# A change to a kernel

A Trainium2 kernel in Tile for eight cores. Each change is traced through the code before it is run; then its result is given, and at the end why.

## The inputs

From the reference program:

~~~python
D_MODEL = 1024
BATCH = 1
SEQ = 256
DEPTH = 2
HEAD_DIM = 64
Q_BLOCK = 128
A_HEADS = 4
A_QK = A_HEADS * 2 * HEAD_DIM
A_V = A_HEADS * 2 * HEAD_DIM
B_HEADS = 8
B_W = B_HEADS * HEAD_DIM
GRID_W = 64
NA_ROWS_MAX = 8
NA_COLS = 16
C_HEADS = 8
C_W = C_HEADS * HEAD_DIM
C_CONFIGS = ((128, 1), (512, 4), (2048, 16))
T5_BUCKETS = 32
T5_MAX_DIST = 1024
T5_HEADS = A_HEADS + C_HEADS
D_FF = 2816
N_BRANCH = 3
IN_SPLITS = [A_QK, A_QK, A_V, B_W, B_W, B_W, C_W, C_W, C_W]
IN_COLS = sum(IN_SPLITS) + N_BRANCH * D_MODEL
EPS = 1e-6
kernel_name = "hybrid_gated_diff_na_dilated_encoder"
_drawn_inputs = setup_float32
def setup_float32(seed: int = 0) -> dict:
    key = jax.random.key(0)
    ks = jax.random.split(key, 26)
    nrm = lambda k, shape, s: jax.random.normal(k, shape, jnp.float32) * s
    gain = lambda k, shape: 1.0 + 0.05 * jax.random.normal(k, shape, jnp.float32)
    D = D_MODEL
    return {
        "x": nrm(ks[0], (BATCH, SEQ, D), 1.0),
        "g_ff1": gain(ks[1], (DEPTH, D)),
        "w1_ff1": nrm(ks[2], (DEPTH, D, D_FF), D ** -0.5),
        "w3_ff1": nrm(ks[3], (DEPTH, D, D_FF), D ** -0.5),
        "w2_ff1": nrm(ks[4], (DEPTH, D_FF, D), D_FF ** -0.5),
        "g_mix": gain(ks[5], (DEPTH, D)),
        "w_in": nrm(ks[6], (DEPTH, D, IN_COLS), D ** -0.5),
        "lam_q1": nrm(ks[7], (DEPTH, HEAD_DIM), 0.1),
        "lam_k1": nrm(ks[8], (DEPTH, HEAD_DIM), 0.1),
        "lam_q2": nrm(ks[9], (DEPTH, HEAD_DIM), 0.1),
        "lam_k2": nrm(ks[10], (DEPTH, HEAD_DIM), 0.1),
        "subln_g": gain(ks[11], (DEPTH, 2 * HEAD_DIM)),
        "na_rpb": nrm(ks[12], (DEPTH, B_HEADS, 2 * NA_ROWS_MAX - 1, 2 * NA_COLS - 1), 0.5),
        "t5_table": nrm(ks[13], (T5_BUCKETS, T5_HEADS), 0.5),
        "w_br_a": nrm(ks[14], (DEPTH, A_V, D), A_V ** -0.5),
        "w_br_b": nrm(ks[15], (DEPTH, B_W, D), B_W ** -0.5),
        "w_br_c": nrm(ks[16], (DEPTH, C_W, D), C_W ** -0.5),
        "w_o": nrm(ks[17], (DEPTH, D, D), D ** -0.5),
        "g_ff2": gain(ks[18], (DEPTH, D)),
        "w1_ff2": nrm(ks[19], (DEPTH, D, D_FF), D ** -0.5),
        "w3_ff2": nrm(ks[20], (DEPTH, D, D_FF), D ** -0.5),
        "w2_ff2": nrm(ks[21], (DEPTH, D_FF, D), D_FF ** -0.5),
        "g_final": gain(ks[22], (D,)),
    }
def setup_float32(seed=0):
    import zlib
    import numpy as np
    out = dict(_drawn_inputs(seed))
    spreads = {}
    factors = {'lam_q2': 5.341}
    for name, (base, spread) in spreads.items():
        noise = np.random.default_rng([zlib.crc32(name.encode()), seed]).standard_normal(out[name].shape)
        drawn = base * np.exp(spread * noise) if base else spread * noise
        out[name] = __import__('jax').numpy.asarray(drawn.astype(out[name].dtype))
    for name, factor in factors.items():
        out[name] = (out[name] * factor).astype(out[name].dtype)
    return out
def setup_inputs():
    return {k: jnp.asarray(v).astype(jnp.bfloat16) for k, v in setup_float32(0).items()}
~~~

## The kernel

This version passes the check below. Parts that the changes do not touch are left out, as marked.

~~~python
import math
from contextlib import ExitStack
import ml_dtypes
import numpy as np
import concourse.bass as bass
from concourse import mybir
BF = mybir.dt.bfloat16
F32 = mybir.dt.float32
I32 = mybir.dt.int32
ALU = mybir.AluOpType
ACT = mybir.ActivationFunctionType
AX = mybir.AxisListType
GROUPS = [list(range(8))]
NEG = -1.0e30
EPS = 1e-6
MAGIC = 1597463007
CORES = ("core_a", "core_b", "hbm")
def input_shard_spec():
    cols = (None, None, CORES)
    rows = (None, CORES, None)
    return {
        "w1_ff1": cols, "w3_ff1": cols, "w2_ff1": rows,
        "w1_ff2": cols, "w3_ff2": cols, "w2_ff2": rows,
        "w_o": rows,
        "g_mix": (None, CORES), "g_ff2": (None, CORES),
    }
def t5_buckets(rel):
    rel = np.asarray(rel)
    n = np.abs(rel)
    nf = np.maximum(n, 1).astype(np.float32)
    large = 8 + (np.log(nf / np.float32(8)) / np.float32(math.log(1024 / 8)) * np.float32(8)).astype(np.int32)
    large = np.minimum(large, 15)
    return np.where(rel > 0, 16, 0) + np.where(n < 8, n, large)
def constants():
    parts, at = [], {}
    def put(name, a):
        full = np.zeros((128, a.shape[1]), np.float32)
        full[: a.shape[0]] = a
        at[name] = (sum(p.shape[1] for p in parts), a.shape[1])
        parts.append(full)
    eye = np.eye(128, dtype=np.float32)
# ... lines 42 to 54 left out
    mult = (np.abs(rel) <= 64) * 1 + (rel % 4 == 0) * 1 + (rel % 16 == 0) * 1
    logc = np.where(mult > 0, np.log(np.maximum(mult, 1)), NEG).astype(np.float32)
    hi = logc.astype(ml_dtypes.bfloat16).astype(np.float32)
    hot = (t5_buckets(rel)[None] == np.arange(32)[:, None]).astype(np.float32)
    hot = np.concatenate([hot, hi[None], (logc - hi)[None]], 0)
    return np.concatenate(parts, 1).astype(ml_dtypes.bfloat16), at, hot.astype(ml_dtypes.bfloat16)
def kernel(tc, ins, outs):
    nc = tc.nc
    out = outs[0]
    V, S, T = nc.vector, nc.scalar, nc.tensor
    table, at, hot_np = constants()
    table_d = nc.inline_tensor(table, name="ctab")
    hot_d = nc.inline_tensor(hot_np, name="chot")
    with ExitStack() as st:
        wp = st.enter_context(tc.sbuf_pool(name="weights", bufs=1))
        ap = st.enter_context(tc.sbuf_pool(name="acts", bufs=1))
        rp = st.enter_context(tc.sbuf_pool(name="rot", bufs=2))
        r1 = st.enter_context(tc.sbuf_pool(name="half", bufs=1))
        pm = st.enter_context(tc.psum_pool(name="pm", bufs=3))
        py = st.enter_context(tc.psum_pool(name="py", bufs=2))
        px = st.enter_context(tc.psum_pool(name="px", bufs=3))
        dp = st.enter_context(tc.tile_pool(name="dram", bufs=1, space=bass.MemoryType.DRAM))
# ... lines 77 to 79 left out
        def bank(pool=pm, tag="mm"):
            return pool.tile([128, 512], F32, name=tag)
        x_nat = [r1.tile([128, 8, 128], BF, name=f"ball{t}")[:].rearrange("p k r -> p (k r)") for t in range(2)]
        grow = ap.tile([1, 1024], BF, name="grow")
        S.dma_start(out=grow[:], in_=ins["g_ff1"][0:1, :])
        for t in range(2):
            nc.sync.dma_start(out=x_nat[t], in_=ins["x"][0, 128 * t:128 * t + 128, :])
        ctab = ap.tile([128, table.shape[1]], BF, name="ctab")
        eye = ap.tile([128, 128], BF, name="eye")
        S.dma_start(out=eye[:], in_=table_d[:, 0:128])
        small = nc.gpsimd.dma_start
        pidp = nc.gpsimd.partition_id()
        hot = ap.tile([34, 512], BF, name="hot")
        S.dma_start(out=hot[:], in_=hot_d[:, :])
        tab2 = ap.tile([34, 2], BF, name="tab2")
        V.memset(tab2[:, 0:1], 0.0)
        V.memset(tab2[:, 1:2], 1.0)
        small(out=tab2[0:32, 0:1], in_=ins["t5_table"][:, bass.ds(pidp // 2, 1)])
        small(out=tab2[0:32, 1:2], in_=ins["t5_table"][:, bass.ds(pidp + 4, 1)])
        def const(name, p=128):
            if name == "eye":
                return eye[0:p, :]
            o, n = at[name]
            return ctab[0:p, o:o + n]
        throttled = []
        def load(dst, src, throttle=True):
            i = nc.sync.dma_start(out=dst, in_=src)
            if throttle and len(throttled) >= 3:
                tc.add_manual_dep(i.ins, throttled[-3].ins.name, mybir.DependencyInfo(mybir.DependencyClass.Sync, mybir.DependencyReason.DATA), reason="few loads in flight")
            throttled.append(i)
            return i
        W, zeroed = {}, []
        def load_ff(name, l, first=False):
            w1 = wp.tile([128, 8, 352], BF, name=f"w1_{name}{l}")
            w3 = wp.tile([128, 8, 352], BF, name=f"w3_{name}{l}")
            w2 = wp.tile([128, 3, 1024], BF, name=f"w2_{name}{l}")
            s1 = ins[f"w1_{name}"][l].rearrange("(k p) f -> p k f", p=128)
            s3 = ins[f"w3_{name}"][l].rearrange("(k p) f -> p k f", p=128)
            for q in range(2):
                ks = slice(4 * q, 4 * q + 4)
                load(w1[:, ks, :], s1[:, ks, :], not first)
                load(w3[:, ks, :], s3[:, ks, :], not first)
            s2 = ins[f"w2_{name}"][l]
            load(w2[:, 0:2, :], s2[0:256, :].rearrange("(c p) d -> p c d", p=128), not first)
            load(w2[0:96, 2, :], s2[256:352, :], not first)
            W[name, l] = (w1, w3, w2)
        def load_mix(l):
            w = wp.tile([128, 8, 1152], BF, name=f"win{l}")
            src = ins["w_in"][l].rearrange("(k p) c -> p k c", p=128)
            wv = w[:, :, 0:768].rearrange("p k (t c) -> p k t c", t=3)
            ha = pid // 2
            for t in (1, 0, 2):
                load(wv[:, :, t, 0:128], src[:, :, bass.ds(ha * 128 + 512 * t, 128)])
                load(wv[:, :, t, 128:192], src[:, :, bass.ds(pid * 64 + 1536 + 512 * t, 64)])
                load(wv[:, :, t, 192:256], src[:, :, bass.ds(pid * 64 + 3072 + 512 * t, 64)])
            for n in range(3):
                load(w[:, :, 768 + 128 * n:896 + 128 * n], src[:, :, bass.ds(pid * 128 + 4608 + 1024 * n, 128)])
            wa = wp.tile([128, 4, 128], BF, name=f"wa{l}")
            wb = wp.tile([128, 8, 128], BF, name=f"wb{l}")
            zeroed.append(wb[64:128, :, :])
            load(wb[0:64, :, :], ins["w_br_b"][l, :, bass.ds(pid * 128, 128)].rearrange("(h p) d -> p h d", p=64))
            wc = wp.tile([128, 8, 128], BF, name=f"wc{l}")
            zeroed.append(wc[0:64, :, :])
            load(wc[64:128, :, :], ins["w_br_c"][l, :, bass.ds(pid * 128, 128)].rearrange("(h p) d -> p h d", p=64))
            load(wa[:], ins["w_br_a"][l, :, bass.ds(pid * 128, 128)].rearrange("(h p) d -> p h d", p=128))
            wo = wp.tile([128, 1024], BF, name=f"wo{l}")
            load(wo[:], ins["w_o"][l])
            W["mix", l] = (w, wa, wb, wc, wo)
        load_ff("ff1", 0, first=True)
        fhl = ap.tile([2, 2, 512], BF, name="fhl")
        fd = dp.tile([4, 512], BF, name="fd")
        x_own = ap.tile([128, 2, 128], BF, name="x_own")
        gown = ap.tile([128, 8], BF, name="gown")
        lam_in = ap.tile([128, 2, 4, 64], BF, name="lam_in")
        bias_b = ap.tile([128, 2, 2, 4, 64], BF, name="bias_b")
        bias_a = ap.tile([64, 2, 256], BF, name="bias_a")
        bias_c = ap.tile([128, 2, 2, 256], BF, name="bias_c")
        gfin = ap.tile([128, 128], BF, name="gfin")
        GI = {("mix", 0): 0, ("mix", 1): 1, ("ff2", 0): 2, ("ff2", 1): 3, ("ff1", 1): 4}
        def small_loads():
            small(out=gown[:, 0:2], in_=ins["g_mix"][:, :].rearrange("l p -> p l"))
            small(out=gown[:, 4:5], in_=ins["g_ff1"][1, bass.ds(pidp * 128, 128)].unsqueeze(1))
            small(out=x_own[:], in_=ins["x"][0, :, bass.ds(pidp * 128, 128)].rearrange("(t p) d -> p t d", p=128))
            small(out=gown[:, 2:4], in_=ins["g_ff2"][:, :].rearrange("l p -> p l"))
            small(out=gown[:, 5:7], in_=ins["subln_g"][:, :].rearrange("l p -> p l"))
            small(out=ctab[:], in_=table_d[:, :])
            small(out=fd[:].rearrange("(a b) f -> a b f", a=2), in_=fhl[:])
            src = fd[0:1, bass.ds((1 - pidp % 2) * 64, 256)]
            small(out=bias_a[:], in_=bass.AP(tensor=src.tensor, offset=src.offset, ap=[[1, 64], [128, 2], [1, 256]]))
            fda = fd[:]
            for b in range(2):
                small(out=bias_c[:, :, b, :], in_=bass.AP(tensor=fda.tensor, offset=fda.offset + (2 + b) * 512, ap=[[1, 128], [128, 2], [1, 256]]))
            rpb = ins["na_rpb"]
            for half in range(2):
                for P in range(2):
                    src = rpb[0].flatten()[bass.ds(pidp * 465 + (6 - 2 * half + P) * 31 - 48, 1)]
                    for l in range(2):
                        small(out=bias_b[64 * P:64 * P + 64, l, half, :, :], in_=bass.AP(tensor=src.tensor, offset=src.offset + 3720 * l, ap=[[1, 64], [31, 4], [1, 64]]))
            for i, nm in enumerate(("lam_q1", "lam_k1", "lam_q2", "lam_k2")):
                small(out=lam_in[:, :, i, :], in_=ins[nm][:, :].partition_broadcast(128))
            gf = ins["g_final"]
            small(out=gfin[:], in_=bass.AP(tensor=gf[:].tensor, offset=gf[:].offset, ap=[[0, 16], [128, 8], [1, 128]]))
        ones = ap.tile([128, 128], BF, name="ones")
        V.memset(ones[:], 1.0)
        def rsqrt_cols(v, rows=128):
            y = rp.tile([128, 1], F32, name="rs_y")[0:rows]
            t = rp.tile([128, 1], F32, name="rs_t")[0:rows]
            V.tensor_scalar(y.bitcast(I32), v.bitcast(I32), -0.5, float(MAGIC), op0=ALU.mult, op1=ALU.add)
            for i in range(2):
                V.tensor_scalar(t, y, v, y, op0=ALU.mult, op1=ALU.mult)
                V.tensor_scalar(t, t, -0.5, 1.5, op0=ALU.mult, op1=ALU.add)
                if i == 0:
                    V.tensor_tensor(y, t, y, op=ALU.mult)
            return y, t
        def mean_eps(total, n):
            v = rp.tile([128, 1], F32, name="rs_v")
            V.tensor_scalar(v[:], total, 1.0 / n, EPS, op0=ALU.mult, op1=ALU.add)
            return v[:]
        class Norm:
            pass
        def row_scales(nm, v, column=False):
            y, t = rsqrt_cols(v)
            dg = rp.tile([128, 128], BF, name="diag")
            V.tensor_scalar(dg[:], const("eye"), y, t, op0=ALU.mult, op1=ALU.mult)
            bp = bank(px, "x")
            T.matmul(bp[:, 0:128], ones[:], dg[:], start=True, stop=True)
            bc = rp.tile([128, 128], F32, name="bc")
            S.copy(bc[:], bp[:, 0:128])
            nm.bc = bc
            if column:
                nm.rs = rp.tile([128, 1], F32, name="rs")
                V.tensor_tensor(nm.rs[:], y, t, op=ALU.mult)
        N = [Norm(), Norm()]
        gb = [bank(py, "y"), bank(py, "y")]
        for q in range(2):
            T.matmul(gb[q][:], ones[0:1, :], grow[:, 512 * q:512 * q + 512], start=True, stop=True)
        for t in range(2):
            h = rp.tile([128, 8, 128], BF, name=f"xall{t}")
            xg0 = rp.tile([128, 8, 128], BF, name=f"ya{t}")[:].rearrange("p k r -> p (k r)")
            for q in range(2):
                V.tensor_tensor(xg0[:, 512 * q:512 * q + 512], x_nat[t][:, 512 * q:512 * q + 512], gb[q][:], op=ALU.mult)
                b = bank()
                for k in range(4):
                    T.matmul(b[:, 128 * k:128 * k + 128], xg0[:, 512 * q + 128 * k:512 * q + 128 * k + 128], const("eye"), start=k == 0, stop=k == 3)
                S.copy(h[:, 4 * q:4 * q + 4, :].rearrange("p k r -> p (k r)"), b[:])
            N[t].x = h
            if t == 0:
                fps = bank(px, "x")
                T.matmul(fps[0:2, :], tab2[:], hot[:], start=True, stop=True)
                V.tensor_copy(fhl[:, 0, :], fps[0:2, :])
                V.tensor_tensor(fhl[:, 1, :], fps[0:2, :], fhl[:, 0, :], op=ALU.subtract)
                small_loads()
        for t in range(2):
            ssq = rp.tile([128, 1], F32, name="ssq")
            junk = r1.tile([128, 8, 128], BF, name=f"y{t}")[:].rearrange("p k r -> p (k r)")
            S.activation(junk, x_nat[t], ACT.Square, accum_out=ssq[:])
            N[t].ssq = ssq
        load_mix(0)
        load_ff("ff2", 0)
        load_ff("ff1", 1)
        load_mix(1)
        load_ff("ff2", 1)
        xres = [ap.tile([128, 128], F32, name=f"xres{t}") for t in range(2)]
        gvec = ap.tile([128, 8], F32, name="gvec")
        gscale = ap.tile([128, 8], F32, name="gscale")
        def own_residual():
            V.tensor_copy(gvec[:, 0:7], gown[:, 0:7])
            b = bank(px, "x")
            for t in range(2):
                T.matmul(b[:, 128 * t:128 * t + 128], x_own[:, t, :], const("eye"), start=t == 0, stop=t == 1)
            for t in range(2):
                V.tensor_copy(xres[t][:], b[:, 128 * t:128 * t + 128])
        coef = ap.tile([128, 2], F32, name="coef")
        gsub = ap.tile([128, 2], F32, name="gsub")
        def tables():
            bb = bias_b[:].rearrange("p l h r k -> p (l h r) k")
            V.tensor_tensor(bb, bb, const("keep").unsqueeze(1).to_broadcast([128, 16, 64]), op=ALU.mult)
            V.tensor_tensor(bb, bb, const("drop").unsqueeze(1).to_broadcast([128, 16, 64]), op=ALU.add)
            V.tensor_scalar(sel[:, bass.ds(pidv * 128, 128)], const("eye"), 4.0, None, op0=ALU.mult)
            for l in range(2):
                lam_init = 0.8 - 0.6 * math.exp(-0.3 * l)
                pr = ap.tile([128, 2, 64], F32, name=f"lampr{l}")
                sm = ap.tile([128, 4], F32, name=f"lamsm{l}")
                V.tensor_tensor(pr[:], lam_in[:, l, 0:4:2, :], lam_in[:, l, 1:4:2, :], op=ALU.mult)
                V.reduce_sum(sm[:, 0:2], pr[:], axis=AX.X)
                S.activation(sm[:, 2:4], sm[:, 0:2], ACT.Exp)
                V.memset(coef[:, l:l + 1], 1.0)
                V.tensor_scalar(coef[64:128, l:l + 1], sm[64:128, 3:4], sm[64:128, 2:3], -lam_init, op0=ALU.subtract, op1=ALU.add)
                V.tensor_scalar(gsub[:, l:l + 1], gvec[:, 5 + l:6 + l], 1.0 - lam_init, None, op0=ALU.mult)
        class Exchange:
            def __init__(self, scale, gcol):
                self.scale, self.gcol = scale, gcol
                self.ya = [rp.tile([128, 8, 128], BF, name=f"ya{t}") for t in range(2)]
                self.xall = [rp.tile([128, 8, 128], BF, name=f"xall{t}") for t in range(2)]
                self.sall = [rp.tile([128, 8, 1], F32, name=f"sall{t}") for t in range(2)]
                outs = [z[:] for t in range(2) for z in (self.ya[t], self.xall[t], self.sall[t])]
                self.ctx = tc.collective(replica_groups=GROUPS, shared_outs=outs, sems=6)
                self.cc = self.ctx.__enter__()
            def send(self, t, y):
                cc = self.cc
                inc = cc.remote_dma_broadcast_einops(self.ya[t][:], y[:], remote_sem=cc.sems[t], rearrange="R p S f -> S p R f")
                cc.wait_inc(cc.sems[t], inc, acquire=[self.ya[t][:]])
            def sum(self, t):
                cc = self.cc
                b = bank(px, "x")
                for r in range(8):
                    T.matmul(b[:, 0:128], const("eye"), self.ya[t][:, r, :], start=r == 0, stop=r == 7)
                V.scalar_tensor_tensor(xres[t][:], b[:, 0:128], self.scale, xres[t][:], op0=ALU.mult, op1=ALU.add)
                xg = r1.tile([128, 128], BF, name=f"xg{t}")
                V.tensor_scalar(xg[:], xres[t][:], gvec[:, self.gcol:self.gcol + 1], None, op0=ALU.mult)
                sq = r1.tile([128, 128], BF, name=f"sq{t}")
                S.activation(sq[:], xres[t][:], ACT.Square)
                inc = cc.remote_dma_broadcast_einops(self.xall[t][:], xg[:], remote_sem=cc.sems[2 + t], repeat="R p f -> S p R f")
                cc.wait_inc(cc.sems[2 + t], inc, acquire=[self.xall[t][:]])
                N[t] = Norm()
                N[t].x, N[t].sq = self.xall[t], sq
            def stat(self, t):
                cc = self.cc
                sp = bank(px, "x")
                T.matmul(sp[:, 0:1], N[t].sq[:], ones[:, 0:1], start=True, stop=True)
                ss = r1.tile([128, 1], F32, name=f"ss{t}")
                V.tensor_copy(ss[:], sp[:, 0:1])
                inc = cc.remote_dma_broadcast_einops(self.sall[t][:], ss[:], remote_sem=cc.sems[4 + t], repeat="R p f -> S p R f")
                cc.wait_inc(cc.sems[4 + t], inc, acquire=[self.sall[t][:]])
            def close(self):
                self.ctx.__exit__(None, None, None)
            def scales(self, t, column=False):
                j = rp.tile([128, 8], F32, name="rs_j")
                v = rp.tile([128, 1], F32, name="rs_v")
                V.tensor_scalar(j[:], self.sall[t][:, :, 0], 1.0 / 1024, EPS / 8, op0=ALU.mult, op1=ALU.add, accum_out=v[:])
                row_scales(N[t], v[:], column)
        FC = (128, 128, 96)
        def ff(name, l, t, hooks={}, last=False, kparts=1):
            run = lambda k: [f() for f in hooks.get(k, ())]
            w1, w3, w2 = W[name, l]
            h = N[t].x
            bs = [bank() for c in range(3)]
            gs = []
            def up(c, j, k0, k1):
                n = FC[c]
                for k in range(k0, k1):
                    T.matmul(bs[c][0:n, 128 * j:128 * j + 128], (w1, w3)[j][:, k, 128 * c:128 * c + n], h[:, k, :], start=(k == 0 and j == 0), stop=(k == 7 and j == 1))
            def act(c):
                n = FC[c]
                s = rp.tile([128, 2, 128], BF, name="s")
                V.tensor_tensor(s[0:n], bs[c][0:n, 0:256].rearrange("p (a r) -> p a r", a=2), N[t].bc[0:n].unsqueeze(1).to_broadcast([n, 2, 128]), op=ALU.mult)
                th = rp.tile([128, 128], F32, name="th")
                S.activation(th[0:n], s[0:n, 0, :], ACT.Tanh, scale=0.5)
                u = rp.tile([128, 128], BF, name="u")
                V.tensor_tensor(u[0:n], s[0:n, 0, :], s[0:n, 1, :], op=ALU.mult)
                g = rp.tile([128, 128], BF, name=f"g{c}")
                V.scalar_tensor_tensor(g[0:n], th[0:n], 1.0, u[0:n], op0=ALU.add, op1=ALU.mult)
                gs.append(g)
            if kparts > 1:
                for c in range(3):
                    for j in range(2):
                        up(c, j, 0, 4)
            k0 = 0 if kparts == 1 else 4
            ys = [bank(py, "y"), bank(py, "y")]
            if last:
                xb = rp.tile([128, 128], BF, name="xb")
                V.tensor_copy(xb[:], xres[t][:])
                for q in range(2):
                    T.matmul(ys[q][:], xb[:], sel[:, 512 * q:512 * q + 512], start=True, stop=False)
            for j in range(2):
                up(0, j, k0, 8)
            run("up0")
            for j in range(2):
                up(1, j, k0, 8)
            run("up1")
            act(0)
            up(2, 0, k0, 8)
            run("mid")
            act(1)
            up(2, 1, k0, 8)
            run("up2")
            act(2)
            if not last:
                for c in range(3):
                    for j in range(8):
                        T.matmul(ys[j // 4][:, 128 * (j % 4):128 * (j % 4) + 128], w2[0:FC[c], c, 128 * j:128 * j + 128], gs[c][0:FC[c], :], start=(c == 0 and j % 4 == 0), stop=(c == 2 and j % 4 == 3))
            else:
                for c in range(3):
                    for q in range(2):
                        T.matmul(ys[q][:], gs[c][0:FC[c], :], w2[0:FC[c], c, 512 * q:512 * q + 512], start=False, stop=c == 2)
            run("down")
            return evac_y(ys, t)
        def evac_y(ys, t):
            y = r1.tile([128, 8, 128], BF, name=f"y{t}")
            S.copy(y[:, 0:4, :].rearrange("p k r -> p (k r)"), ys[0][:])
            V.tensor_copy(y[:, 4:8, :].rearrange("p k r -> p (k r)"), ys[1][:])
            return y
        qa = ap.tile([128, 2, 128], BF, name="qa")
        qb = ap.tile([128, 2, 128], BF, name="qb")
        qc = ap.tile([128, 2, 128], BF, name="qc")
        vt = ap.tile([128, 2, 384], BF, name="vt")
        kt = ap.tile([128, 2, 256], BF, name="kt")
        sel = ap.tile([128, 1024], BF, name="sel")
        for z in zeroed[0:2] + [qa[:], qb[:], qc[:], vt[:]] + zeroed[2:4] + [sel[:]]:
            nc.gpsimd.memset(z, 0.0)
        def qkv(l, t, hooks):
            w = W["mix", l][0]
            h = N[t].x
            b = bank()
            order = (256, 384, 0, 128)
            for i, c0 in enumerate(order):
                for k in range(8):
                    T.matmul(b[:, c0:c0 + 128], w[:, k, c0:c0 + 128], h[:, k, :], start=(i == 0 and k == 0), stop=(i == 3 and k == 7))
            hooks[0]()
            bv = bank()
            for k in range(8):
                T.matmul(bv[:, 0:256], h[:, k, :], w[:, k, 512:768], start=k == 0, stop=k == 7)
            hooks[1]()
            bc, rs = N[t].bc, N[t].rs
            V.tensor_tensor(kt[:, :, 128 * t:128 * t + 128], b[:, 256:512].rearrange("p (a r) -> p a r", a=2), bc[:].unsqueeze(1).to_broadcast([128, 2, 128]), op=ALU.mult)
            par = pidv % 2
            for m in range(2):
                ps = slice(64 * m, 64 * m + 64)
                V.scalar_tensor_tensor(qa[ps, t, 64 * m:64 * m + 64], b[ps, bass.ds(par * 64, 64)], 0.125, bc[ps, bass.ds(par * 64, 64)], op0=ALU.mult, op1=ALU.mult)
            V.scalar_tensor_tensor(qb[0:64, t, :], b[0:64, 128:256], 0.125, bc[0:64], op0=ALU.mult, op1=ALU.mult)
            V.scalar_tensor_tensor(qc[64:128, t, :], b[64:128, 128:256], 0.125, bc[64:128], op0=ALU.mult, op1=ALU.mult)
            S.activation(vt[:, t, 0:192], bv[:, 0:192], ACT.Copy, scale=rs[:, 0:1])
            S.activation(vt[:, t, 320:384], bv[:, 192:256], ACT.Copy, scale=rs[:, 0:1])
        def gates(l, t):
            w = W["mix", l][0]
            h = N[t].x
            b = bank()
            for n in range(3):
                for k in range(8):
                    T.matmul(b[:, 128 * n:128 * n + 128], w[:, k, 768 + 128 * n:896 + 128 * n], h[:, k, :], start=(n == 0 and k == 0), stop=(n == 2 and k == 7))
            return b
        def gates_act(t, b):
            z = r1.tile([128, 3, 128], BF, name=f"z{t}")
            V.tensor_tensor(z[:], b[:, 0:384].rearrange("p (n r) -> p n r", n=3), N[t].bc[:].unsqueeze(1).to_broadcast([128, 3, 128]), op=ALU.mult)
            tg = r1.tile([128, 384], F32, name=f"tg{t}")
            S.activation(tg[:], z[:].rearrange("p n r -> p (n r)"), ACT.Tanh, scale=0.5)
            return tg
        def scores_a(l, t):
            b = bank()
            T.matmul(b[:, 0:256], const("flip2", 64), bias_a[:, 1 - t, :], start=True, stop=False)
            T.matmul(b[:, 0:256], qa[:, t, :], kt[:, 0, :], start=False, stop=True)
            return b
        def scores_bc(l, t):
            b = bank(py, "y")
            T.matmul(b[:, 0:256], const("flip"), bias_b[:, l, t, :, :].rearrange("p r k -> p (r k)"), start=True, stop=False)
            T.matmul(b[:, 256:512], const("flip"), bias_c[:, 1 - t, 0, :], start=False, stop=False)
            T.matmul(b[:, 256:512], const("flip"), bias_c[:, 1 - t, 1, :], start=False, stop=False)
            T.matmul(b[:, 0:256], qb[:, t, :], kt[:, 1, :], start=False, stop=False)
            T.matmul(b[:, 256:512], qc[:, t, :], kt[:, 1, :], start=False, stop=True)
            return b
        def row_max(b, n, name):
            mx = rp.tile([128, 2], F32, name="mx" + name)
            V.reduce_max(mx[:, 0:n], b[:, 0:256 * n].rearrange("p (a k) -> p a k", a=n), axis=AX.X)
            nm = rp.tile([128, 2], F32, name="nm" + name)
            V.tensor_scalar(nm[:, 0:n], mx[:, 0:n], -1.0, None, op0=ALU.mult)
            return nm
        def exps(b, nm, n, name):
            p = rp.tile([128, n, 256], BF, name="p" + name)
            den = rp.tile([128, 2], F32, name="den" + name)
            for i in range(n):
                S.activation(p[:, i, :], b[:, 256 * i:256 * i + 256], ACT.Exp, bias=nm[:, i:i + 1], scale=1.0, accum_out=den[:, i:i + 1])
            return p, den
        def inverse(den, n, name):
            rd = rp.tile([128, 2], F32, name="rd" + name)
            V.reciprocal(rd[:, 0:n], den[:, 0:n])
            return rd
        def turn_a(l, p, den):
            rd = inverse(den, 1, "a")
            da = rp.tile([128, 64], BF, name="da")
            V.tensor_scalar(da[:], const("eye2"), rd[:, 0:1], coef[:, l:l + 1], op0=ALU.mult, op1=ALU.mult)
            b = bank()
            for kh in range(2):
                T.matmul(b[:, 64 * kh:64 * kh + 64], p[:, 0, 128 * kh:128 * kh + 128], da[:], start=kh == 0, stop=kh == 1)
            return b
        def turn_bc(p, den):
            rd = inverse(den, 2, "b")
            db = rp.tile([128, 2, 128], BF, name="db")
            for i in range(2):
                V.tensor_scalar(db[:, i, :], const("eye"), rd[:, i:i + 1], None, op0=ALU.mult)
# ... lines 459 to 462 left out
            sb = rp.tile([128, 512], BF, name="sb")
            S.copy(sb[:], pt[:])
            return sb
        def values_bc(t, sb):
            ob = bank(px, "x")
            for kh in range(2):
                for i in range(2):
                    T.matmul(ob[:, 0:128], vt[:, kh, 128 + 128 * i:256 + 128 * i], sb[:, 256 * kh + 128 * i:256 * kh + 128 * i + 128], start=(kh == 0 and i == 0), stop=(kh == 1 and i == 1))
            o = r1.tile([128, 128], BF, name=f"obc{t}")
            S.copy(o[:], ob[:, 0:128])
            return o
        def values_a(turned):
            sa = rp.tile([128, 2, 2, 64], BF, name="sa")
# ... lines 476 to 480 left out
            on = rp.tile([128, 128], BF, name="on")
            sq = rp.tile([128, 128], BF, name="sqa")
            ss = rp.tile([128, 1], F32, name="ssa")
# ... lines 484 to 486 left out
        def norm_a(l, on, ss):
            y, t = rsqrt_cols(mean_eps(ss[:], 128))
            dg = rp.tile([128, 128], BF, name="dga")
            V.tensor_scalar(dg[:], const("eye"), y, t, op0=ALU.mult, op1=ALU.mult)
            bt = bank(px, "x")
            T.matmul(bt[:, 0:128], on[:], dg[:], start=True, stop=True)
            o = r1.tile([128, 128], BF, name="oa")
            V.tensor_scalar(o[:], bt[:, 0:128], gsub[:, l:l + 1], None, op0=ALU.mult)
            return o
        def merge(l, t, oa, obc, tg):
            _, wa, wb, wc, wo = W["mix", l]
            b = bank()
            for i, w in enumerate((wb, wc)):
                for h in range(8):
                    T.matmul(b[:, 128 + 128 * i:256 + 128 * i], w[:, h, :], obc[:, h, :], start=(i == 0 and h == 0), stop=False)
            yield
            for h in range(4):
                T.matmul(b[:, 0:128], wa[:, h, :], oa[:, 2 * h:2 * h + 2, 64 * t:64 * t + 64], start=False, stop=h == 3)
            gm = rp.tile([128, 384], F32, name="gm")
            V.scalar_tensor_tensor(gm[:], tg[:], 1.0, b[:, 0:384], op0=ALU.add, op1=ALU.mult)
            m1 = rp.tile([128, 128], F32, name="m1")
            m = rp.tile([128, 128], BF, name="m")
            V.tensor_tensor(m1[:], gm[:, 0:128], gm[:, 128:256], op=ALU.add)
            V.tensor_tensor(m[:], m1[:], gm[:, 256:384], op=ALU.add)
            yield
            ys = [bank(py, "y"), bank(py, "y")]
            for j in range(8):
                T.matmul(ys[j // 4][:, 128 * (j % 4):128 * (j % 4) + 128], wo[:, 128 * j:128 * j + 128], m[:], start=j % 4 == 0, stop=j % 4 == 3)
            yield evac_y(ys, t)
        def ff_stage(name, l, pend, gcol, summed=False):
            if pend:
                hooks = {"up1": [lambda: pend.scales(0)]}
                if not summed:
                    hooks["up1"].append(lambda: pend.sum(1))
                    hooks["mid"] = [lambda: pend.stat(1)]
            else:
                hooks = {"up1": [lambda: row_scales(N[0], mean_eps(N[0].ssq[:], 1024))]}
            y = ff(name, l, 0, hooks, kparts=1 if pend else 2)
            if pend:
                pend.close()
            X = Exchange(0.25, gcol)
            X.send(0, y)
            hooks = {"up0": [lambda: pend.scales(1)] if pend else [lambda: row_scales(N[1], mean_eps(N[1].ssq[:], 1024)), own_residual], "up1": [lambda: X.sum(0)], "mid": [lambda: X.stat(0)]}
            y = ff(name, l, 1, hooks)
            X.send(1, y)
            return X
        def mix_stage(l, X):
            qkv(l, 0, (lambda: X.sum(1), lambda: (X.scales(0, True), X.stat(1), X.close())))
            g0 = gates(l, 0)
            tg = [gates_act(0, g0)]
            qkv(l, 1, (lambda: X.scales(1, True), lambda: None))
            sa = [scores_a(l, t) for t in range(2)]
            sb = [scores_bc(l, t) for t in range(2)]
            na = [row_max(sa[t], 1, "a") for t in range(2)]
            nb = [row_max(sb[t], 2, "b") for t in range(2)]
            pa = [exps(sa[t], na[t], 1, "a") for t in range(2)]
            pb = [exps(sb[t], nb[t], 2, "b") for t in range(2)]
            g1 = gates(l, 1)
            ta = [turn_a(l, *pa[t]) for t in range(2)]
            on, ss = values_a(ta)
            sb0 = turn_bc(*pb[0])
            sb1 = turn_bc(*pb[1])
            oa = norm_a(l, on, ss)
            ob = [values_bc(0, sb0), values_bc(1, sb1)]
            tg.append(gates_act(1, g1))
            oall = r1.tile([128, 8, 128], BF, name="oall")
            ball = [r1.tile([128, 8, 128], BF, name=f"ball{t}") for t in range(2)]
            with tc.collective(replica_groups=GROUPS, shared_outs=[oall[:], ball[0][:], ball[1][:]], sems=3) as cc:
                for i, (dst, src) in enumerate(((ball[0], ob[0]), (ball[1], ob[1]), (oall, oa))):
                    inc = cc.remote_dma_broadcast_einops(dst[:], src[:], remote_sem=cc.sems[i], repeat="R p f -> S p R f")
                    cc.wait_inc(cc.sems[i], inc, acquire=[dst[:]])
            X = Exchange(0.5, GI["ff2", l])
            ms = [merge(l, t, oall, ball[t], tg[t]) for t in range(2)]
            for i in range(2):
                for m in ms:
                    next(m)
            for t in range(2):
                X.send(t, next(ms[t]))
            for t in range(2):
                X.sum(t)
            for t in range(2):
                X.stat(t)
            return X
        X = ff_stage("ff1", 0, None, GI["mix", 0])
        tables()
        X = mix_stage(0, X)
        X = ff_stage("ff2", 0, X, GI["ff1", 1], summed=True)
        X = ff_stage("ff1", 1, X, GI["mix", 1])
        X = mix_stage(1, X)
        fya = [rp.tile([128, 8, 128], BF, name=f"ya{t}") for t in range(2)]
        fall = [rp.tile([128, 8, 128], BF, name=f"xall{t}") for t in range(2)]
        X.close()
        ysend = [ff("ff2", 1, 0, {"up1": [lambda: X.scales(0)]}, last=True)]
        with tc.collective(replica_groups=GROUPS, shared_outs=[z[:] for z in fya + fall], sems=4) as cc:
            def send(t):
                inc = cc.remote_dma_broadcast_einops(fya[t][:], ysend[t][:], remote_sem=cc.sems[t], rearrange="R (S p) c f -> S (p c) R f")
                cc.wait_inc(cc.sems[t], inc, acquire=[fya[t][:]])
            def finish(t):
                b = bank(px, "x")
                for r in range(8):
                    T.matmul(b[:, 0:128], const("eye"), fya[t][:, r, :], start=r == 0, stop=r == 7)
                fq = rp.tile([128, 128], BF, name="fq")
                fs = rp.tile([128, 1], F32, name="fs")
                S.activation(fq[:], b[:, 0:128], ACT.Square, scale=0.25, accum_out=fs[:])
                fsb = rp.tile([128, 1], BF, name="fsb")
                V.tensor_copy(fsb[:], fs[:])
                fr = rp.tile([128, 1], BF, name="fr")
                V.tensor_tensor(fr[:], fs[:], fsb[:], op=ALU.subtract)
                sp = bank(px, "x")
                T.matmul(sp[:, 0:1], const("blk"), fsb[:], start=True, stop=False)
                T.matmul(sp[:, 0:1], const("blk"), fr[:], start=False, stop=True)
                xf = rp.tile([128, 128], F32, name="xf")
                V.scalar_tensor_tensor(xf[:], b[:, 0:128], 0.25, gfin[:], op0=ALU.mult, op1=ALU.mult)
                y, r = rsqrt_cols(mean_eps(sp[:, 0:1], 1024))
                fo = rp.tile([128, 128], BF, name="fo")
                V.tensor_scalar(fo[:], xf[:], y, r, op0=ALU.mult, op1=ALU.mult)
                inc = cc.remote_dma_broadcast_einops(fall[t][:], fo[:], remote_sem=cc.sems[2 + t], repeat="R p f -> S p R f")
                cc.wait_inc(cc.sems[2 + t], inc, acquire=[fall[t][:]])
            send(0)
            ysend.append(ff("ff2", 1, 1, {"up0": [lambda: X.scales(1)], "up1": [lambda: finish(0)]}, last=True))
            send(1)
            finish(1)
        for t in range(2):
            dst = out[0, 128 * t:128 * t + 128, :].rearrange("(r p) (c f) -> (p c) r f", r=8, c=8)
            nc.sync.dma_start(out=dst, in_=fall[t][:])
~~~

## The check

Each version is built for the chip and then run in the instruction-level simulator with its race detector on. The run must end, and the outputs must be finite and agree with the reference within bounds. A version can fail by a data race, a semaphore race, a deadlock, NaN or inf, wrong values, a read of memory that it has not written, or a refusal by the build. The simulator fills memory that was never written with NaN and refuses most reads of bytes that still belong to an earlier tile. Tile gives a tile its slot at its first write; tiles of one tag take their slots in the order in which the code first writes them, while other ready work may be reordered; a deadlock over slots is found when the kernel is built.

## Change 1, to the kernel above

~~~diff
--- before.py
+++ after.py
@@ -108,7 +108,21 @@
                 tc.add_manual_dep(i.ins, throttled[-3].ins.name, mybir.DependencyInfo(mybir.DependencyClass.Sync, mybir.DependencyReason.DATA), reason="few loads in flight")
             throttled.append(i)
             return i
-        W, zeroed = {}, []
+        W = {}
+        qa = ap.tile([128, 2, 128], BF, name="qa")
+        qb = ap.tile([128, 2, 128], BF, name="qb")
+        qc = ap.tile([128, 2, 128], BF, name="qc")
+        vt = ap.tile([128, 2, 384], BF, name="vt")
+        kt = ap.tile([128, 2, 256], BF, name="kt")
+        sel = ap.tile([128, 1024], BF, name="sel")
+        wbc = [[wp.tile([128, 8, 128], BF, name=f"{z}{l}") for z in ("wb", "wc")] for l in range(2)]
+        ones = ap.tile([128, 128], BF, name="ones")
+        V.memset(ones[:], 1.0)
+        for z in (qa[:], qb[:], qc[:], vt[:], sel[:]):
+            V.memset(z, 0.0)
+        for l in range(2):
+            V.memset(wbc[l][0][64:128, :, :], 0.0)
+            V.memset(wbc[l][1][0:64, :, :], 0.0)
         def load_ff(name, l, first=False):
             w1 = wp.tile([128, 8, 352], BF, name=f"w1_{name}{l}")
             w3 = wp.tile([128, 8, 352], BF, name=f"w3_{name}{l}")
@@ -132,14 +146,13 @@
                 load(wv[:, :, t, 0:128], src[:, :, bass.ds(ha * 128 + 512 * t, 128)])
                 load(wv[:, :, t, 128:192], src[:, :, bass.ds(pid * 64 + 1536 + 512 * t, 64)])
                 load(wv[:, :, t, 192:256], src[:, :, bass.ds(pid * 64 + 3072 + 512 * t, 64)])
+            if l == 0:
+                bias_loads()
             for n in range(3):
                 load(w[:, :, 768 + 128 * n:896 + 128 * n], src[:, :, bass.ds(pid * 128 + 4608 + 1024 * n, 128)])
             wa = wp.tile([128, 4, 128], BF, name=f"wa{l}")
-            wb = wp.tile([128, 8, 128], BF, name=f"wb{l}")
-            zeroed.append(wb[64:128, :, :])
+            wb, wc = wbc[l]
             load(wb[0:64, :, :], ins["w_br_b"][l, :, bass.ds(pid * 128, 128)].rearrange("(h p) d -> p h d", p=64))
-            wc = wp.tile([128, 8, 128], BF, name=f"wc{l}")
-            zeroed.append(wc[0:64, :, :])
             load(wc[64:128, :, :], ins["w_br_c"][l, :, bass.ds(pid * 128, 128)].rearrange("(h p) d -> p h d", p=64))
             load(wa[:], ins["w_br_a"][l, :, bass.ds(pid * 128, 128)].rearrange("(h p) d -> p h d", p=128))
             wo = wp.tile([128, 1024], BF, name=f"wo{l}")
@@ -156,31 +169,34 @@
         bias_c = ap.tile([128, 2, 2, 256], BF, name="bias_c")
         gfin = ap.tile([128, 128], BF, name="gfin")
         GI = {("mix", 0): 0, ("mix", 1): 1, ("ff2", 0): 2, ("ff2", 1): 3, ("ff1", 1): 4}
-        def small_loads():
-            small(out=gown[:, 0:2], in_=ins["g_mix"][:, :].rearrange("l p -> p l"))
+        def own_loads():
             small(out=gown[:, 4:5], in_=ins["g_ff1"][1, bass.ds(pidp * 128, 128)].unsqueeze(1))
             small(out=x_own[:], in_=ins["x"][0, :, bass.ds(pidp * 128, 128)].rearrange("(t p) d -> p t d", p=128))
-            small(out=gown[:, 2:4], in_=ins["g_ff2"][:, :].rearrange("l p -> p l"))
-            small(out=gown[:, 5:7], in_=ins["subln_g"][:, :].rearrange("l p -> p l"))
-            small(out=ctab[:], in_=table_d[:, :])
-            small(out=fd[:].rearrange("(a b) f -> a b f", a=2), in_=fhl[:])
-            src = fd[0:1, bass.ds((1 - pidp % 2) * 64, 256)]
-            small(out=bias_a[:], in_=bass.AP(tensor=src.tensor, offset=src.offset, ap=[[1, 64], [128, 2], [1, 256]]))
-            fda = fd[:]
-            for b in range(2):
-                small(out=bias_c[:, :, b, :], in_=bass.AP(tensor=fda.tensor, offset=fda.offset + (2 + b) * 512, ap=[[1, 128], [128, 2], [1, 256]]))
             rpb = ins["na_rpb"]
             for half in range(2):
                 for P in range(2):
                     src = rpb[0].flatten()[bass.ds(pidp * 465 + (6 - 2 * half + P) * 31 - 48, 1)]
                     for l in range(2):
                         small(out=bias_b[64 * P:64 * P + 64, l, half, :, :], in_=bass.AP(tensor=src.tensor, offset=src.offset + 3720 * l, ap=[[1, 64], [31, 4], [1, 64]]))
+            src = fd[0:1, bass.ds((1 - pidp % 2) * 64, 256)]
+            small(out=bias_a[:], in_=bass.AP(tensor=src.tensor, offset=src.offset, ap=[[1, 64], [128, 2], [1, 256]]))
+        def gain_loads():
+            q = nc.sync.dma_start
+            q(out=gown[:, 0:2], in_=ins["g_mix"][:, :].rearrange("l p -> p l"))
+            q(out=gown[:, 2:4], in_=ins["g_ff2"][:, :].rearrange("l p -> p l"))
+            q(out=gown[:, 5:7], in_=ins["subln_g"][:, :].rearrange("l p -> p l"))
+            q(out=fd[:].rearrange("(a b) f -> a b f", a=2), in_=fhl[:])
+        def bias_loads():
+            nc.sync.dma_start(out=ctab[:], in_=table_d[:, :])
+            fda = fd[:]
+            for b in range(2):
+                nc.sync.dma_start(out=bias_c[:, :, b, :], in_=bass.AP(tensor=fda.tensor, offset=fda.offset + (2 + b) * 512, ap=[[1, 128], [128, 2], [1, 256]]))
+        def lambda_loads():
             for i, nm in enumerate(("lam_q1", "lam_k1", "lam_q2", "lam_k2")):
-                small(out=lam_in[:, :, i, :], in_=ins[nm][:, :].partition_broadcast(128))
+                nc.sync.dma_start(out=lam_in[:, :, i, :], in_=ins[nm][:, :].partition_broadcast(128))
+        def final_loads():
             gf = ins["g_final"]
-            small(out=gfin[:], in_=bass.AP(tensor=gf[:].tensor, offset=gf[:].offset, ap=[[0, 16], [128, 8], [1, 128]]))
-        ones = ap.tile([128, 128], BF, name="ones")
-        V.memset(ones[:], 1.0)
+            nc.sync.dma_start(out=gfin[:], in_=bass.AP(tensor=gf[:].tensor, offset=gf[:].offset, ap=[[0, 16], [128, 8], [1, 128]]))
         def rsqrt_cols(v, rows=128):
             y = rp.tile([128, 1], F32, name="rs_y")[0:rows]
             t = rp.tile([128, 1], F32, name="rs_t")[0:rows]
@@ -197,48 +213,50 @@
             return v[:]
         class Norm:
             pass
-        def row_scales(nm, v, column=False):
-            y, t = rsqrt_cols(v)
-            dg = rp.tile([128, 128], BF, name="diag")
-            V.tensor_scalar(dg[:], const("eye"), y, t, op0=ALU.mult, op1=ALU.mult)
-            bp = bank(px, "x")
-            T.matmul(bp[:, 0:128], ones[:], dg[:], start=True, stop=True)
-            bc = rp.tile([128, 128], F32, name="bc")
-            S.copy(bc[:], bp[:, 0:128])
-            nm.bc = bc
+        def newton(nm, column=False):
+            y, t = rsqrt_cols(nm.v)
+            nm.dg = rp.tile([128, 128], BF, name="diag")
+            V.tensor_scalar(nm.dg[:], const("eye"), y, t, op0=ALU.mult, op1=ALU.mult)
             if column:
                 nm.rs = rp.tile([128, 1], F32, name="rs")
                 V.tensor_tensor(nm.rs[:], y, t, op=ALU.mult)
+        def spread(nm):
+            bp = bank(px, "x")
+            T.matmul(bp[:, 0:128], ones[:], nm.dg[:], start=True, stop=True)
+            nm.bc = rp.tile([128, 128], F32, name="bc")
+            S.copy(nm.bc[:], bp[:, 0:128])
         N = [Norm(), Norm()]
         gb = [bank(py, "y"), bank(py, "y")]
         for q in range(2):
             T.matmul(gb[q][:], ones[0:1, :], grow[:, 512 * q:512 * q + 512], start=True, stop=True)
-        for t in range(2):
+        def first(t):
             h = rp.tile([128, 8, 128], BF, name=f"xall{t}")
             xg0 = rp.tile([128, 8, 128], BF, name=f"ya{t}")[:].rearrange("p k r -> p (k r)")
             for q in range(2):
                 V.tensor_tensor(xg0[:, 512 * q:512 * q + 512], x_nat[t][:, 512 * q:512 * q + 512], gb[q][:], op=ALU.mult)
-                b = bank()
+                b = bank(px, "x")
                 for k in range(4):
                     T.matmul(b[:, 128 * k:128 * k + 128], xg0[:, 512 * q + 128 * k:512 * q + 128 * k + 128], const("eye"), start=k == 0, stop=k == 3)
                 S.copy(h[:, 4 * q:4 * q + 4, :].rearrange("p k r -> p (k r)"), b[:])
             N[t].x = h
-            if t == 0:
-                fps = bank(px, "x")
-                T.matmul(fps[0:2, :], tab2[:], hot[:], start=True, stop=True)
-                V.tensor_copy(fhl[:, 0, :], fps[0:2, :])
-                V.tensor_tensor(fhl[:, 1, :], fps[0:2, :], fhl[:, 0, :], op=ALU.subtract)
-                small_loads()
-        for t in range(2):
             ssq = rp.tile([128, 1], F32, name="ssq")
             junk = r1.tile([128, 8, 128], BF, name=f"y{t}")[:].rearrange("p k r -> p (k r)")
             S.activation(junk, x_nat[t], ACT.Square, accum_out=ssq[:])
-            N[t].ssq = ssq
+            N[t].v = mean_eps(ssq[:], 1024)
+        own_loads()
+        first(0)
+        fps = bank(px, "x")
+        T.matmul(fps[0:2, :], tab2[:], hot[:], start=True, stop=True)
+        V.tensor_copy(fhl[:, 0, :], fps[0:2, :])
+        V.tensor_tensor(fhl[:, 1, :], fps[0:2, :], fhl[:, 0, :], op=ALU.subtract)
+        gain_loads()
         load_mix(0)
+        lambda_loads()
         load_ff("ff2", 0)
         load_ff("ff1", 1)
         load_mix(1)
         load_ff("ff2", 1)
+        final_loads()
         xres = [ap.tile([128, 128], F32, name=f"xres{t}") for t in range(2)]
         gvec = ap.tile([128, 8], F32, name="gvec")
         gscale = ap.tile([128, 8], F32, name="gscale")
@@ -307,7 +325,8 @@
                 j = rp.tile([128, 8], F32, name="rs_j")
                 v = rp.tile([128, 1], F32, name="rs_v")
                 V.tensor_scalar(j[:], self.sall[t][:, :, 0], 1.0 / 1024, EPS / 8, op0=ALU.mult, op1=ALU.add, accum_out=v[:])
-                row_scales(N[t], v[:], column)
+                N[t].v = v[:]
+                newton(N[t], column)
         FC = (128, 128, 96)
         def ff(name, l, t, hooks={}, last=False, kparts=1):
             run = lambda k: [f() for f in hooks.get(k, ())]
@@ -327,6 +346,8 @@
                 S.activation(th[0:n], s[0:n, 0, :], ACT.Tanh, scale=0.5)
                 u = rp.tile([128, 128], BF, name="u")
                 V.tensor_tensor(u[0:n], s[0:n, 0, :], s[0:n, 1, :], op=ALU.mult)
+                return n, th, u
+            def gate(c, n, th, u):
                 g = rp.tile([128, 128], BF, name=f"g{c}")
                 V.scalar_tensor_tensor(g[0:n], th[0:n], 1.0, u[0:n], op0=ALU.add, op1=ALU.mult)
                 gs.append(g)
@@ -334,6 +355,7 @@
                 for c in range(3):
                     for j in range(2):
                         up(c, j, 0, 4)
+                run("part")
             k0 = 0 if kparts == 1 else 4
             ys = [bank(py, "y"), bank(py, "y")]
             if last:
@@ -347,13 +369,16 @@
             for j in range(2):
                 up(1, j, k0, 8)
             run("up1")
-            act(0)
+            a0 = act(0)
             up(2, 0, k0, 8)
             run("mid")
-            act(1)
+            a1 = act(1)
+            gate(0, *a0)
             up(2, 1, k0, 8)
             run("up2")
-            act(2)
+            a2 = act(2)
+            gate(1, *a1)
+            gate(2, *a2)
             if not last:
                 for c in range(3):
                     for j in range(8):
@@ -369,14 +394,6 @@
             S.copy(y[:, 0:4, :].rearrange("p k r -> p (k r)"), ys[0][:])
             V.tensor_copy(y[:, 4:8, :].rearrange("p k r -> p (k r)"), ys[1][:])
             return y
-        qa = ap.tile([128, 2, 128], BF, name="qa")
-        qb = ap.tile([128, 2, 128], BF, name="qb")
-        qc = ap.tile([128, 2, 128], BF, name="qc")
-        vt = ap.tile([128, 2, 384], BF, name="vt")
-        kt = ap.tile([128, 2, 256], BF, name="kt")
-        sel = ap.tile([128, 1024], BF, name="sel")
-        for z in zeroed[0:2] + [qa[:], qb[:], qc[:], vt[:]] + zeroed[2:4] + [sel[:]]:
-            nc.gpsimd.memset(z, 0.0)
         def qkv(l, t, hooks):
             w = W["mix", l][0]
             h = N[t].x
@@ -513,28 +530,30 @@
             for j in range(8):
                 T.matmul(ys[j // 4][:, 128 * (j % 4):128 * (j % 4) + 128], wo[:, 128 * j:128 * j + 128], m[:], start=j % 4 == 0, stop=j % 4 == 3)
             yield evac_y(ys, t)
-        def ff_stage(name, l, pend, gcol, summed=False):
-            if pend:
-                hooks = {"up1": [lambda: pend.scales(0)]}
-                if not summed:
-                    hooks["up1"].append(lambda: pend.sum(1))
-                    hooks["mid"] = [lambda: pend.stat(1)]
+        def ff_stage(name, l, pend, gcol, nxt, summed=False):
+            if pend is None:
+                hooks = {"part": [lambda: (first(1), newton(N[0]))], "up1": [lambda: spread(N[0])], "down": [lambda: newton(N[1])]}
+            elif summed:
+                hooks = {"up0": [lambda: spread(N[0])]}
             else:
-                hooks = {"up1": [lambda: row_scales(N[0], mean_eps(N[0].ssq[:], 1024))]}
+                hooks = {"up0": [lambda: spread(N[0])], "up1": [lambda: pend.sum(1)], "mid": [lambda: pend.stat(1)], "down": [lambda: pend.scales(1)]}
             y = ff(name, l, 0, hooks, kparts=1 if pend else 2)
             if pend:
                 pend.close()
             X = Exchange(0.25, gcol)
             X.send(0, y)
-            hooks = {"up0": [lambda: pend.scales(1)] if pend else [lambda: row_scales(N[1], mean_eps(N[1].ssq[:], 1024)), own_residual], "up1": [lambda: X.sum(0)], "mid": [lambda: X.stat(0)]}
+            hooks = {"up0": [lambda: spread(N[1])], "up1": [lambda: X.sum(0)], "mid": [lambda: X.stat(0)], "down": [lambda: X.scales(0, nxt)]}
+            if pend is None:
+                hooks["up0"].append(own_residual)
             y = ff(name, l, 1, hooks)
             X.send(1, y)
             return X
         def mix_stage(l, X):
-            qkv(l, 0, (lambda: X.sum(1), lambda: (X.scales(0, True), X.stat(1), X.close())))
+            qkv(l, 0, (lambda: (X.sum(1), spread(N[0])), lambda: (X.stat(1), X.close())))
             g0 = gates(l, 0)
+            X.scales(1, True)
             tg = [gates_act(0, g0)]
-            qkv(l, 1, (lambda: X.scales(1, True), lambda: None))
+            qkv(l, 1, (lambda: spread(N[1]), lambda: None))
             sa = [scores_a(l, t) for t in range(2)]
             sb = [scores_bc(l, t) for t in range(2)]
             na = [row_max(sa[t], 1, "a") for t in range(2)]
@@ -566,17 +585,19 @@
                 X.sum(t)
             for t in range(2):
                 X.stat(t)
+            for t in range(2):
+                X.scales(t)
             return X
-        X = ff_stage("ff1", 0, None, GI["mix", 0])
+        X = ff_stage("ff1", 0, None, GI["mix", 0], True)
         tables()
         X = mix_stage(0, X)
-        X = ff_stage("ff2", 0, X, GI["ff1", 1], summed=True)
-        X = ff_stage("ff1", 1, X, GI["mix", 1])
+        X = ff_stage("ff2", 0, X, GI["ff1", 1], False, summed=True)
+        X = ff_stage("ff1", 1, X, GI["mix", 1], True)
         X = mix_stage(1, X)
         fya = [rp.tile([128, 8, 128], BF, name=f"ya{t}") for t in range(2)]
         fall = [rp.tile([128, 8, 128], BF, name=f"xall{t}") for t in range(2)]
         X.close()
-        ysend = [ff("ff2", 1, 0, {"up1": [lambda: X.scales(0)]}, last=True)]
+        ysend = [ff("ff2", 1, 0, {"up0": [lambda: spread(N[0])]}, last=True)]
         with tc.collective(replica_groups=GROUPS, shared_outs=[z[:] for z in fya + fall], sems=4) as cc:
             def send(t):
                 inc = cc.remote_dma_broadcast_einops(fya[t][:], ysend[t][:], remote_sem=cc.sems[t], rearrange="R (S p) c f -> S (p c) R f")
@@ -603,7 +624,7 @@
                 inc = cc.remote_dma_broadcast_einops(fall[t][:], fo[:], remote_sem=cc.sems[2 + t], repeat="R p f -> S p R f")
                 cc.wait_inc(cc.sems[2 + t], inc, acquire=[fall[t][:]])
             send(0)
-            ysend.append(ff("ff2", 1, 1, {"up0": [lambda: X.scales(1)], "up1": [lambda: finish(0)]}, last=True))
+            ysend.append(ff("ff2", 1, 1, {"up0": [lambda: spread(N[1])], "up1": [lambda: finish(0)]}, last=True))
             send(1)
             finish(1)
         for t in range(2):
~~~

### Trace

1. The hunks in order.
 - (a) `qa, qb, qc, vt, kt, sel`, the four `wb`/`wc` tiles and `ones` move to the front. The memsets go from `nc.gpsimd` to `V`.
 - (b) `load_mix` takes `wb, wc` from `wbc[l]`, and calls `bias_loads()` when `l == 0`.
 - (c) `small_loads` is split into `own_loads`, `gain_loads`, `bias_loads`, `lambda_loads` and `final_loads`. It touches `gown`, `x_own`, `bias_b`, `bias_a`, `bias_c`, `fd`, `ctab`, `lam_in`, `gfin`, on the gpsimd and sync queues.
 - (d) `row_scales` becomes `newton` and `spread`: tags `diag`, `bc`, `rs`, and a `px` bank.
 - (e) The input loop becomes `first(t)`, with transposes in `px` instead of `pm`. `own_loads()` comes first, and the other loaders are placed around it.
 - (f) `Exchange.scales` calls `newton` only.
 - (g) `ff` splits `act` into `act` and `gate`, and adds the hook "part".
 - (h) The old allocation and memset block goes.
 - (i) `ff_stage`, `mix_stage` and the tail move `scales` and `spread`.

2. Hunk (a). Does each memset precede the load into its tile? `V.memset(wbc[l][0][64:128, :, :], 0.0)` covers partitions 64 to 127. The load writes `wb[0:64, :, :]`. For `wc` the halves are swapped. The ranges are disjoint and together cover 128 partitions. `qa`, `qb`, `qc`, `vt` and `sel` are zeroed before `qkv` or `tables` writes them. `kt` is not zeroed, but both trips of `qkv` write `kt[:, :, 128 * t:128 * t + 128]`, columns 0-127 then 128-255, before `scores_a`. `ones` is written before `gb` reads it. No tile changes size or pool, so no space sum is needed.

3. Hunk (b). `zeroed` is gone. Does anything still use it? Its readers were the two appends and the memset loop, all removed. `pid` comes from left-out lines 77 to 79 or thereabouts and is used there as before.

4. Hunk (c), one tile at a time. `gown` columns 4, 0-1, 2-3 and 5-6 are all written before `own_residual` reads `gown[:, 0:7]` in the second `ff`. `ctab` is written in `bias_loads` during `load_mix(0)`. Its readers are `tables`, the attention code and `finish`, all later. `const("eye")` uses the separate `eye` tile. `lam_in` is loaded before `tables`, and `gfin` before `finish`. The moved copies do not cast: `fhl` to `fd` is BF to BF, and `table_d` to `ctab` is BF to BF, so the sync queue is legal for them. The Trainium skill's DMA page reserves casts, accumulates and indirect DMAs for the gpsimd path, and these are plain copies.

5. `fd` is a DRAM tile, `dp.tile([4, 512], BF, name="fd")`. Who writes it first? The only writer is in `gain_loads`: `q(out=fd[:].rearrange("(a b) f -> a b f", a=2), in_=fhl[:])`. The readers are two. `bias_loads` reads at `fda.offset + (2 + b) * 512`, rows 2 and 3. `own_loads` reads `src = fd[0:1, bass.ds((1 - pidp % 2) * 64, 256)]` and then `small(out=bias_a[:], in_=bass.AP(tensor=src.tensor, offset=src.offset, ap=[[1, 64], [128, 2], [1, 256]]))`.

6. The call order is `own_loads()`, `first(0)`, the `fps` matmul, the two `fhl` copies, `gain_loads()`, `load_mix(0)`. The `bias_c` reads inside `load_mix(0)` follow the write. The `bias_a` read in `own_loads()` comes before it. With `pidp` even the offset is 64: partition 0, block 0 reads elements 64 to 319, and partition 63, block 1 reads 64 + 63 + 128 = 255 to 510. With `pidp` odd the range is 0 to 446. All are in row 0, which nothing has written.

7. Could a dependency turn that order round? Tile derives dependencies from the traced order of accesses. At the trace of the `bias_a` DMA, `fd` has no earlier write, so there is nothing to wait for. The later `fd` write sees an earlier reader and can only be held behind that read. No manual dependency names the `bias_a` copy; the only `add_manual_dep` is in `load`. The old code ran `small(out=fd[:]...` and then the `bias_a` copy in one function after `fhl` was computed. The split moved the reader ahead of the writer. The suspicion stands: this is a read of memory never written, on all eight cores.

8. Its consequence if the read were let through: `bias_a` would hold NaN, `scores_a` would multiply it through `const("flip2", 64)`, and the NaN would spread over the scores. That is later than the read itself.

9. Hunk (d). `newton` leaves `nm.dg`, and `spread` reads it. `diag` has two slots. In the first stage `newton(N[0])` runs in "part", `spread(N[0])` in "up1", `newton(N[1])` in "down", and `spread(N[1])` in the next "up0". At most two are live. At the end of `mix_stage`, `scales(0)` and `scales(1)` fill both, and they are read by `spread(N[0])` and `spread(N[1])` before the next "down" calls `X.scales(0, nxt)`.

10. Hunk (e). `first(1)` runs in "part", before `ys` is first written in `py`, so the `gb` banks are still live for `gb[q][:]`. The three `pm` banks are held by `bs`, and `first` now uses `px`, so the moved transposes need no fourth `pm` slot. `rs_v` holds two values, one for each `t`, both live until their `newton`. Inside `load_ff` the parameter `first` is only local, so it does not collide with the function.

11. Hunk (f). `scales(0)` in the "down" hook reads `sall[0]` after `stat(0)` in "mix" order: "mid" precedes "down". In the closing lines of `mix_stage`, `stat(0)`, `stat(1)` precede the two `scales`. The `wait_inc` with `acquire=[self.sall[t][:]]` stands before each read. In `mix_stage`, `X.scales(1, True)` follows `X.stat(1)` and `X.close()`, with its acquire already traced.

12. Correction to step 11: the hook key is "mid", not "mix"; the order found is unchanged.

13. Hunk (g). `th` and `u` have two slots. `act(0)`, `act(1)` fill them; `gate(0)` frees the first before `act(2)` takes it. `gate(1)` and `gate(2)` follow. No cycle arises over these slots. `gs` is appended in the order 0, 1, 2.

14. Hunk (i). In the unsummed stage `pend.sum(1)` in "up1" makes a new `N[1]`, `pend.stat(1)` follows in "mid", and `pend.scales(1)` in "down"; `spread(N[1])` in the second `ff` finds `dg`. `qkv` reads `N[t].rs` after `newton` with `column` true: `nxt` is `True` for both ff1 stages. The bodies of `turn_bc` and `values_a` are partly left out and are unchanged.

15. Weighing. The single fault is the `bias_a` copy from `fd` ahead of the only write of `fd`. It is certain on every schedule, because the traced order gives the reader no writer to follow. It is met as the read itself, ahead of any NaN in the scores. A refusal at the build would be the same fault noticed earlier. The forecast is a read of memory that was never written.

Verdict before the run: it reads memory that it has not written, or goes out of bounds (chance of passing: 3 in 100).

### Result

The version produced NaN or inf.

~~~text
concourse.bass_interp.WorkerFailure: Worker process crashed during simulation: 1 (exit code 1), 2 (exit code 1), 3 (exit code 1), 4 (exit code 1), 5 (exit code 1), 6 (exit code 1), 7 (exit code 1), 8 (exit code 1)
Worker 1 raised bass_rust.NonfiniteError: fd_172 has 32768 nan elements, 100%
(The other workers' errors are in this exception's `raised`, and on stderr.)
~~~

## Trying a fix

Steps 5 to 7 found this fault: own_loads() copies bias_a out of fd before gain_loads() writes it. The access pattern [[1, 64], [128, 2], [1, 256]] reads 64 * 2 * 256 = 32768 elements, exactly the NaN count reported at 100% for fd_172.

~~~diff
--- before.py
+++ after.py
@@ -179,6 +179,4 @@
                     for l in range(2):
                         small(out=bias_b[64 * P:64 * P + 64, l, half, :, :], in_=bass.AP(tensor=src.tensor, offset=src.offset + 3720 * l, ap=[[1, 64], [31, 4], [1, 64]]))
-            src = fd[0:1, bass.ds((1 - pidp % 2) * 64, 256)]
-            small(out=bias_a[:], in_=bass.AP(tensor=src.tensor, offset=src.offset, ap=[[1, 64], [128, 2], [1, 256]]))
         def gain_loads():
             q = nc.sync.dma_start
@@ -187,4 +185,6 @@
             q(out=gown[:, 5:7], in_=ins["subln_g"][:, :].rearrange("l p -> p l"))
             q(out=fd[:].rearrange("(a b) f -> a b f", a=2), in_=fhl[:])
+            src = fd[0:1, bass.ds((1 - pidp % 2) * 64, 256)]
+            small(out=bias_a[:], in_=bass.AP(tensor=src.tensor, offset=src.offset, ap=[[1, 64], [128, 2], [1, 256]]))
         def bias_loads():
             nc.sync.dma_start(out=ctab[:], in_=table_d[:, :])
~~~

The bias_a copy now follows the only write of fd in traced order, so it waits for that write across the two queues. It stays on gpsimd, whose register pidp supplies its offset. No tile or byte is added, and scores_a still reads bias_a much later. The remaining risk is a second fault hidden behind the early stop, among the moved scales, spreads and loads; recounting their slots shows none. Chance of passing: 87 in 100.

The patched version passed the check.

The run confirms that the traced order was the whole of what failed this check; the patched version was not run on a chip. The patch cures the fault. It gives up no part of the change: the `bias_a` copy stays on the gpsimd queue, still behind the `bias_b` copies. The top of `bias_loads` also stands after the `fd` write in traced order, so it should do as well (not run). The other moved loads passed together, and none was tested alone.

## Why change 1 failed

The deciding rule comes from how Tile derives dependencies: a read waits for a write only if that write is traced before it, and a write traced later can only be ordered behind that read. Before the change, the order inside `small_loads` protected these lines, since the `fd` write stood ahead of all three copies out of it, one into `bias_a` and two into `bias_c`.

On a chip there is harm too (not run): nothing else fills `bias_a`, so `scores_a` would add whatever stale bytes `fd` held instead of the bias.

The trace in hindsight. Steps 5 to 7 reached the real cause, and step 6's offsets recount correctly: 64 to 510 for even `pidp`, 0 to 446 for odd.

The form of the report differs from step 15's closing "a read of memory that was never written": the checker reported that very read as a `NonfiniteError`, because unwritten bytes are NaN. It came at the read, as steps 8 and 15 placed it, before any score.

The result also settles step 15's open doubt about a refusal at the build: the kernel was built and simulated. Eight workers crashed, which fits step 7's "on all eight cores", though only worker 1's error is printed.

Step 3's place for `pid` ("or thereabouts") rested on left-out lines. The trace named no second fault, and the patched version showed none in this check.

To carry over. When one loader function is split and its parts are called at different points, check for every DRAM scratch tile that its write is traced before each read; Tile cannot make a read wait for a write that the code reaches later.
